# A change to a kernel

A Trainium2 kernel in raw Bass. Each change is traced through the code before it is run; then its result is given, and at the end why.

## The inputs

From the reference program:

~~~python
D_MODEL = 1024
BATCH = 1
SEQ = 1024
DEPTH = 1
CHUNK = 64
Q_BLOCK = 128
FOX_HEAD_DIM = 64
FOX_WIDTH = D_MODEL // 2
FOX_HEADS = FOX_WIDTH // FOX_HEAD_DIM
MLSTM_HEAD_DIM = 128
MLSTM_WIDTH = D_MODEL - FOX_WIDTH
MLSTM_HEADS = MLSTM_WIDTH // MLSTM_HEAD_DIM
MIX_WIDTH = FOX_WIDTH + MLSTM_WIDTH
CONV_WIDTH = 4
D_FF = 2816
N_MOD = 9
EPS = 1e-6
IN_SIZES = (FOX_WIDTH, FOX_WIDTH, FOX_WIDTH, FOX_HEADS,
            MLSTM_WIDTH, MLSTM_WIDTH, MLSTM_WIDTH, MLSTM_WIDTH, MLSTM_HEADS, MLSTM_HEADS)
IN_COLS = sum(IN_SIZES)
kernel_name = 'hymba_fox_mlstm_macaron_adaln'
_drawn_inputs = setup_inputs
def setup_inputs(seed: int = 0) -> dict:
    key = jax.random.key(seed)
    ks = jax.random.split(key, 20)
    f32 = jnp.float32
    def dense(k, shape, fan_in):
        return jax.random.normal(k, shape, f32) * fan_in ** -0.5
    def small(k, shape, s=0.02):
        return jax.random.normal(k, shape, f32) * s
    L = DEPTH
    return {
        'x': jax.random.normal(ks[0], (BATCH, SEQ, D_MODEL), f32),
        'c': jax.random.normal(ks[1], (BATCH, D_MODEL), f32),
        'w_ada': dense(ks[2], (L, D_MODEL, N_MOD * D_MODEL), D_MODEL),
        'b_ada': small(ks[3], (L, N_MOD * D_MODEL)),
        'w_ffn1_in': dense(ks[4], (L, D_MODEL, 2 * D_FF), D_MODEL),
        'w_ffn1_out': dense(ks[5], (L, D_FF, D_MODEL), D_FF),
        'w_mix_in': dense(ks[6], (L, D_MODEL, IN_COLS), D_MODEL),
        'b_fox_f': jnp.linspace(1.0, 5.0, FOX_HEADS, dtype=f32)[None] + small(ks[7], (L, FOX_HEADS), 0.1),
        'b_m_i': small(ks[8], (L, MLSTM_HEADS), 0.1),
        'b_m_f': jnp.linspace(3.0, 6.0, MLSTM_HEADS, dtype=f32)[None] + small(ks[9], (L, MLSTM_HEADS), 0.1),
        'w_conv': dense(ks[10], (L, CONV_WIDTH, 2 * MLSTM_WIDTH), CONV_WIDTH),
        'b_conv': small(ks[11], (L, 2 * MLSTM_WIDTH)),
        'g_mhn': 1.0 + small(ks[12], (L, MLSTM_WIDTH)),
        'w_mix_out': dense(ks[13], (L, MIX_WIDTH, D_MODEL), MIX_WIDTH),
        'w_ffn2_in': dense(ks[14], (L, D_MODEL, 2 * D_FF), D_MODEL),
        'w_ffn2_out': dense(ks[15], (L, D_FF, D_MODEL), D_FF),
        'g_final': 1.0 + small(ks[16], (D_MODEL,)),
    }
def setup_inputs(seed=0):
    import zlib
    import numpy as np
    out = dict(_drawn_inputs(seed))
    spreads = {}
    factors = {'b_m_i': 64.0, 'b_conv': 8.0, 'g_mhn': 24.86, 'g_final': 2.836}
    for name, (base, spread) in spreads.items():
        noise = np.random.default_rng([zlib.crc32(name.encode()), seed]).standard_normal(out[name].shape)
        drawn = base * np.exp(spread * noise) if base else spread * noise
        out[name] = jnp.asarray(drawn.astype(out[name].dtype))
    for name, factor in factors.items():
        out[name] = (out[name] * factor).astype(out[name].dtype)
    return out
~~~

## The kernel

This version passes the check below. Parts that the changes do not touch are left out, as marked.

~~~python
import math
from collections import namedtuple
from contextlib import ExitStack
import concourse.bass as bass
from concourse import mybir
F32 = mybir.dt.float32
F32R = mybir.dt.float32r
BF16 = mybir.dt.bfloat16
ALU = mybir.AluOpType
ACT = mybir.ActivationFunctionType
AX = mybir.AxisListType
P = 128
BANK = 512
EPS = 1e-6
NEG = -1e30
Part = namedtuple("Part", "sync gpsimd scalar vector tensor")
class Core:
    X, H_HI, H_LO = 0, 32, 64
# ... lines 19 to 28 left out
    def __init__(self, nc, ctx, x):
        self.nc, self.ctx, self.sems, self.spent = nc, ctx, [], []
        self.S, self.D = x.shape[1], x.shape[2]
        self.KD = self.D // P
        self.NS = self.S // P
        self.NH = self.S // BANK
# ... lines 35 to 39 left out
        self.h_hi = self.sb("h_hi", [P, self.KD, self.S], F32R)
        self.h_lo = self.sb("h_lo", [P, self.KD, self.S], F32R)
        self.bank = ctx.enter_context(nc.psum_tensor("bank", [P, 8, BANK], F32))
# ... lines 43 to 45 left out
    def at(self, name, shape, kb, dt=F32):
        return self.nc.alloc_sbuf_tensor_at(name, shape, dt, offset=self.origin + int(kb * 1024))
# ... lines 48 to 59 left out
class Norm:
    def __init__(self, core, tag, shift, scale1, junk, xn, first_bank, places=None, dve_tiles=(5, 7),
                 all_dve=False, columns=None):
        self.columns = columns
# ... lines 64 to 70 left out
        if columns is not None:
# ... lines 72 to 80 left out
    def load(self, sp, m):
        sp.dma_start(self.shift, self.c.mod(m)).then_inc(self.loaded, 16)
        sp.dma_start(self.scale1, self.c.mod(m + 1)).then_inc(self.loaded, 16)
        if self.columns is not None:
            shift = self.c.mod_rows[m * self.c.D:(m + 1) * self.c.D].rearrange("(k p) -> p k", p=P)
            with self.c.nc.allow_non_contiguous_dma(reason="the shift by feature, 8 columns"):
                sp.dma_start(self.columns, shift).then_inc(self.columns_loaded, 16)
    def by_column(self, t):
        return self.columns is not None and t >= 4
# ... lines 90 to 96 left out
    def inverse(self, pool, t, rest=EPS):
# ... lines 98 to 141 left out
    def keep_hi(self, act, t):
        for half in range(2):
# ... lines 144 to 149 left out
            for k in range(4):
                ins = act.activation(self._h(self.c.h_hi, t, half)[:, k, :], self._turned(t, half)[:, k, :], ACT.Identity,
                                     bias=self.columns[:, 4 * half + k:4 * half + k + 1])
            ins.then_inc(self.hi_done, 1)
    def keep_lo(self, dve, t):
        for half in range(2):
# ... lines 156 to 162 left out
            for k in range(4):
                ins = dve.scalar_tensor_tensor(h_lo[:, k, :], turned[:, k, :], self.columns[:, 4 * half + k:4 * half + k + 1],
# ... lines 165 to 209 left out
class HalvedInput:
    OF = {"p1": "b11", "p2": "b21", "p3": "b22", "p6": "t2", "p7": "t3", "p5": "t1", "p4": "t4"}
    OPS = tuple(OF.values())
    def __init__(self, core, tag):
        self.c = core
        at = lambda n, *a: core.at(f"{tag}_{n}", *a)
        self.raw = at("h_raw", [P, core.KD, core.S], core.H_LO)
# ... lines 217 to 239 left out
    def source(self, op, k):
        c = self.c
        return {"b11": self.t1_raw[:, k, :], "t1": self.t1_raw[:, k, :],
                "b21": self.t4_raw[:, k, :], "t4": self.t4_raw[:, k, :],
                "t2": self.t2_raw[:, k, :], "b12": self.raw[:, k, BANK:c.S], "t3": self.raw[:, k, BANK:c.S],
                "b22": self.raw[:, 4 + k, BANK:c.S]}[op]
# ... lines 246 to 265 left out
    def cut_lo(self, eng, op, after=None, ks=range(4)):
# ... lines 267 to 302 left out
class InWeights:
# ... lines 304 to 308 left out
    def __init__(self, core, tag, buf, w_in, first, plain=False):
        self.c, self.buf, self.first, self.plain = core, buf, first, plain
# ... lines 311 to 322 left out
    def before(self, b):
        return 0 if b == 0 else self.N * (b - self.skip) + 8 * self.skip
    def after(self, b, p, g):
        return self.before(b) + 2 * self.order(b).index(p) + g + 1
# ... lines 327 to 334 left out
        ks = slice(4 * half, 4 * half + 4)
# ... lines 336 to 376 left out
    def sum2(self, pool, b):
        for g in range(2):
            pool.wait_ge(self.lo_done, self.before(b) + 1 + g)
# ... lines 380 to 388 left out
    def cut_hi(self, act, b, m, freed=None):
        q, p = self.before(b) + m, self.order(b)[m // 2]
# ... lines 391 to 400 left out
    def cut_lo(self, pool, b, m):
        q = self.before(b) + m
# ... lines 403 to 422 left out
        at = [c.SMALL]
# ... lines 424 to 453 left out
class Start:
# ... lines 455 to 459 left out
    ROWS = (P, STEPS * TILES - P)
    CHANGED = ((0, 0, ALU.mult, 0.5), (0, 64, ALU.add, 1.0), (1, 32, ALU.add, 1.0), (1, 64, ALU.mult, 0.5))
    def __init__(self, core, x, c_vec, w_ada, b_ada, buf, halved):
        self.c, self.x, self.c_vec, self.w_ada, self.b_ada, self.hv = core, x, c_vec, w_ada, b_ada, halved
        D = core.D
# ... lines 465 to 480 left out
        self.b_turned, self.b_kept, self.c_act_done = s("b_turned"), s("b_kept"), s("c_act_done")
# ... lines 482 to 501 left out
    def load(self, sp, first_weights):
        KD, D = self.c.KD, self.c.D
# ... lines 504 to 507 left out
        columns = self.w_ada[0, :, 0:2 * D].rearrange("a (v h n) -> h a v n", v=2, h=2)
        def piece(half, k):
# ... lines 510 to 513 left out
            sp.dma_start(self.pieces[half][k].rearrange("p (v n) -> p v n", v=2), columns[half, k * P:(k + 1) * P])\
                .then_inc(self.piece_loaded[k], 16)
        for k in range(KD):
            piece(0, k)
        first_weights(0)
        for k in range(KD):
            piece(1, k)
# ... lines 521 to 534 left out
    def rest_part(self, rows, a):
        r0 = sum(self.ROWS[:a])
        return rows[2 * self.c.D + r0 * self.G:2 * self.c.D + (r0 + self.ROWS[a]) * self.G].rearrange("(r n) -> r n", n=self.G)
# ... lines 538 to 633 left out
    def pe_columns(self, pe, half, columns, vector, first, ks=range(4)):
        KD = self.c.KD
        for i in ks:
            for v in range(2):
                r, at = v * KD + half * KD // 2 + i, v * KD // 2 + i
                mm = pe.matmul(self.c.bank[:, self.COLS_BANK[half][i // 2], r:r + 1],
                               columns[:, at * P:(at + 1) * P], vector, start=(first and v == 0 and i % 2 == 0), stop=not first, skip_group_check=True)
# ... lines 641 to 643 left out
        first = k == self.BY_PE[half][0]
# ... lines 645 to 652 left out
    def dve_sum(self, dve, half, k):
        n = self.BY_DVE[half].index(k)
        self.wait_piece(dve, half, k)
        piece, acc, c_k = self.pieces[half][k], self.acc[half], self.c_act[:, k:k + 1]
        if n == 0:
            dve.tensor_scalar(acc, piece, c_k, None, ALU.mult).then_inc(self.summed, 1)
        elif half == 0 and k == self.BY_DVE[0][-1]:
            self.wait_summed(dve, half, self.BY_DVE[half][n - 1])
            for part in range(2):
                cut = lambda t: t.rearrange("p (v n) -> p v n", v=2)[:, :, part * 2 * P:(part + 1) * 2 * P]
                dve.scalar_tensor_tensor(cut(acc), cut(piece), c_k, cut(acc), ALU.mult, ALU.add).then_inc(self.summed, 1)
        else:
            self.wait_summed(dve, half, self.BY_DVE[half][n - 1])
            dve.scalar_tensor_tensor(acc, piece, c_k, acc, ALU.mult, ALU.add).then_inc(self.summed, 1)
# ... lines 667 to 685 left out
    def dve_modulate(self, dve, k):
        if k == 0:
            dve.wait_ge(self.kept_high, 4)
        KD, piece, made = self.c.KD, self.hv.source(("b11", "b21")[k // 4], k % 4), (self.h_b11, self.h_b21)[k // 4]
        dve.tensor_scalar(piece, piece, self.mcol[:, KD + k:KD + k + 1], self.mcol[:, k:k + 1],
                          ALU.mult, ALU.add).then_inc(made, 1)
    def act_modulate(self, act, op, k):
        tiles, half = (4, 0) if op == "b11" else (self.c.NS, ("b12", "b22").index(op))
        KD, r, piece = self.c.KD, 4 * half + k, self.hv.source(op, k)
# ... lines 695 to 697 left out
        act.activation(piece, piece, ACT.Identity, scale=self.mcol[:, KD + r:KD + r + 1],
                       bias=self.mcol[:, r:r + 1]).then_inc({"b11": self.h_b11, "b12": self.h_b12, "b22": self.h_b22}[op], 1)
    def dve_rest(self, dve, b, k):
        c, last = self.c.KD * (b - 1) + k, self.c.KD - 1
# ... lines 702 to 726 left out
    def dve_rows(self, dve):
        dve.wait_ge(self.rows_steps, 1)
        dve.wait_ge(self.small_loaded, 64)
        for a in range(2):
            rows = slice(0, self.ROWS[a])
            dve.tensor_tensor(self.rest_rows[rows, a, :], self.rows_bank(a), self.rest_bias[rows, a, :], ALU.add)\
# ... lines 733 to 792 left out
        for bank, i in ((4, U2), (6, U3)):
# ... lines 794 to 882 left out
class FfnOut:
    ORDER = ("p1", "p5", "p6", "p3", "p7", "p2", "p4")
    X = ("p1", "p6", "p7", "p4")
# ... lines 886 to 939 left out
    def sum_w(self, dve, n):
# ... lines 941 to 945 left out
        before = self.ORDER[self.ORDER.index(p) - 1] if p != "p7" else "p6"
        dve.wait_ge(self.lo_done, 2 * self.n_of(before if p != "p4" else "p7", j) + 2)
# ... lines 948 to 969 left out
        last = range(len(self.items) - self.BY_TILE, len(self.items))
# ... lines 971 to 985 left out
    def multiply_tile(self, pe, n, i):
        p, j = self.items[n]
        at = self.ORDER.index(p)
        bank = (4 if p in self.X else 0) + i
        if j == 0 and p not in ("p1", "p5"):
            before = max(k for k in range(at) if (self.ORDER[k] in self.X) == (p in self.X))
            pe.wait_ge(self.evicted, 4 * before + i + 1)
# ... lines 993 to 995 left out
        dst, first = self.c.bank[:, bank, :], j == 0 and p in self.FRESH
# ... lines 997 to 1000 left out
        at, d = self.ORDER.index(p), self.TARGET[p][1]
# ... lines 1002 to 1010 left out
        at, (h, d) = self.ORDER.index(p), self.TARGET[p]
# ... lines 1012 to 1029 left out
def ffn(core, tag, buf, halved, weights, w_out, spill, x_dram, gate_row, next_mod=None, g_final=None, out=None,
        start_in=None, after=None, lead=None):
    nc, KD, D, NS = core.nc, core.KD, core.D, core.NS
# ... lines 1033 to 1054 left out
    norm = Norm(core, tag + "n", buf.shift[:, :], buf.scale1[:, :], buf.junk[:, :], buf.xn, 0,
                (0, 1, 2, 3, 4, 5, 0, 1), dve_tiles=range(NS), all_dve=True,
                columns=buf.shift_columns[:, :] if next_mod is not None else None)
    if after:
        after.first_sems, after.last_sems = core.sems[:used_first], core.sems[used_first:]
# ... lines 1060 to 1072 left out
    def sync(sp):
# ... lines 1074 to 1085 left out
        for b in range(STEPS):
# ... lines 1087 to 1098 left out
            if b + 2 < STEPS:
                sp.wait_ge(weights.lo_done, weights.before(b + 1))
# ... lines 1101 to 1105 left out
            if b == LAST:
                sp.wait_ge(weights.lo_done, weights.before(STEPS))
# ... lines 1108 to 1118 left out
        sp.wait_ge(p_ready, weights.before(STEPS))
# ... lines 1120 to 1155 left out
    def gpsimd(pool):
# ... lines 1157 to 1177 left out
        for t in range(4):
            norm.inverse(pool, t)
# ... lines 1180 to 1186 left out
        for t in range(4, NS):
            if next_mod is not None:
                norm.inverse(pool, t)
            else:
                norm.inverse(pool, t, half_sums[:, t - 4:t - 3])
# ... lines 1192 to 1487 left out
    def tensor(pe):
        def product(b, m):
            q, g, p, e = weights.before(b) + m, m % 2, weights.order(b)[m // 2], b - FIRST
# ... lines 1491 to 1512 left out
            if lead and b == 0:
                lead.before(pe, p, g)
# ... lines 1515 to 1559 left out
class Chain:
    def __init__(self, eng, sem):
        self.eng, self.sem, self.base, self.done, self.per = eng, sem, 0, 0, 0
    def at(self, i):
        if isinstance(i, int) and i == 0:
            self.start, self.per = self.done, 0
        elif self.per == 0:
            self.per = self.done - self.start
        if not (isinstance(i, int) and i == 0):
            self.base, self.done = i * self.per, self.start
# ... lines 1570 to 1575 left out
class MixerStart:
    EARLY = 4
    GATES_BANK = (7, 2)
    def __init__(self, core, w_mix_in, b_fox_f, b_m_i, b_m_f, w_conv, b_conv, g_mhn):
        KD = core.KD
        FH, MH, TAPS = b_fox_f.shape[1], b_m_i.shape[1], w_conv.shape[1]
        NG = FH + 2 * MH
        self.core, self.biases, self.w_conv, self.b_conv, self.g_mhn = (core, (b_fox_f, b_m_i, b_m_f), w_conv,
                                                                        b_conv, g_mhn)
# ... lines 1585 to 1604 left out
    def w_load(self, sp, slot, c, src):
        if not (isinstance(c, int) and c == 0):
# ... lines 1607 to 1618 left out
    def load(self, sp):
# ... lines 1620 to 1622 left out
        for piece in range(2):
            self.w_load(sp, piece, 0, w_in[:, 2 * piece:2 * piece + 2, 2 * FW:3 * FW])
        with self.core.nc.allow_non_contiguous_dma(reason="16 gate columns"):
# ... lines 1626 to 1635 left out
        for piece in range(2, 4):
            self.w_load(sp, piece % 2, 1, w_in[:, 2 * piece:2 * piece + 2, 2 * FW:3 * FW])
# ... lines 1638 to 1646 left out
    def cut_lo(self, dve):
        for piece in range(2):
            dve.wait_ge(self.w_hi_done[piece], 1)
            dve.tensor_tensor(self.w_lo[:, piece, :], self.raw_w[:, piece, :], self.w_hi[:, piece, :].bitcast(F32),
                              ALU.subtract).then_inc(self.w_lo_done[piece], 1)
# ... lines 1652 to 1686 left out
def mixer(core, ms, w_mix_in, b_fox_f, b_m_i, b_m_f, w_conv, b_conv, g_mhn, w_mix_out,
          gate_row, x_spill):
    nc, KD, D, S, NS = core.nc, core.KD, core.D, core.S, core.NS
    FH, MH = b_fox_f.shape[1], b_m_i.shape[1]
# ... lines 1691 to 1693 left out
    PAIRS = FH // 2
# ... lines 1695 to 1704 left out
    gate_rows = nc.dram_tensor("gate_rows", (NR * S,), F32, kind="Internal").ap()
# ... lines 1706 to 1718 left out
    yT_fox = sb("yT_fox", [P, PAIRS, S])
# ... lines 1720 to 1723 left out
    neg_done, exp_done, ln_done = s("neg_done"), s("exp_done"), s("ln_done")
    logf_done = s("logf_done")
    sums_ready, rows_ready = s("sums_ready"), s("rows_ready")
    rows_turned, rows_kept, rows_stored = s("rows_turned"), s("rows_kept"), s("rows_stored")
    const_turned, const_kept = s("const_turned"), s("const_kept")
    dve_step, act_step, pool_step = s("dve_step"), s("act_step"), s("pool_step")
    v_ready, v_kept_even, v_kept_odd = s("v_ready"), s("v_kept_even"), s("v_kept_odd")
    fq_ready, fq_kept, fq_cut = s("fq_ready"), s("fq_kept"), s("fq_cut")
    cum_loaded, cum_masked = s("cum_loaded"), s("cum_masked")
    score_ready, logit_done, prob_done = s("score_ready"), s("logit_done"), s("prob_done")
# ... lines 1734 to 1739 stand in the diff
    max_done, args_done, weights_done = s("max_done"), s("args_done"), s("weights_done")
    conv_done, silu_done = s("conv_done"), s("silu_done")
    sig_done, sg_done = s("sig_done"), s("sg_done")
    kt_ready, kw_done = s("kt_ready"), s("kw_done")
    qk_ready, sp_done = s("qk_ready"), s("sp_done")
    u_ready, state_done = s("u_ready"), s("state_done")
    max_turned, max_kept = s("max_turned"), s("max_kept")
    late_mask_set = s("late_mask_set")
    num_ready, inter_kept, o_done = s("num_ready"), s("inter_kept"), s("o_done")
    sq_done, var_done, rpow_done = s("sq_done"), s("var_done"), s("rpow_done")
# ... lines 1750 to 1760 left out
    fq_hi, fq_lo = fsb("fq_hi", [P, S], F32R), fsb("fq_lo", [P, S], F32R)
    fk_hi, fk_lo = fsb("fk_hi", [P, S], F32R), fsb("fk_lo", [P, S], F32R)
    cum_bc = fsb("cum_bc", [P, 2, S])
    RP = 3
    prob = fsb("prob", [P, RP, S])
# ... lines 1766 to 1769 left out
    logf = esb("logf", [P, NS, NG])
    cum_in = esb("cum_in", [P, NS, NG])
    total = esb("total", [P, NS, NG])
    before = esb("before", [P, NS, FH])
    rows_in = esb("rows_in", [P, NR, NS])
    rows_out = esb("rows_out", [NR * NS, P])
    upper = esb("upper", [P, P])
    ones = esb("ones", [P, P])
    early.close()
    zrows = prob[:, 0, :]
# ... lines 1780 to 1786 stand in the diff
    fox.close()
    late = ExitStack()
    yT_ml = core.sb("mx_yT_ml", [P, MH, S], ctx=late)
    mo = core.sb("mx_mo", [P, S], ctx=late)
    ml = ExitStack()
    msb = lambda n, *a: core.sb(f"mx_{n}", *a, ctx=ml)
    v_ml = msb("v_ml", [P, NS, MH, V1])
    pre_q = msb("pre_q", [P, TAPS - 1 + S])
    pre_k = msb("pre_k", [P, TAPS - 1 + S])
    sg = msb("sg", [P, S])
    mqT = msb("mqT", [P, S])
    mkT = msb("mkT", [P, NS * V1])
    kw = msb("kw", [P, NS * V1])
    dec = msb("dec", [P, S])
# ... lines 1801 to 1808 left out
    yf_hi, yf_lo = core.at("mx_yf_hi", [P, PAIRS, BANK], 0, F32R), core.at("mx_yf_lo", [P, PAIRS, BANK], 8, F32R)
# ... lines 1810 to 1813 left out
    kw_c = kw[:, 0:S]
    C_V = (0, 0)
    C_F = (2, 2)
    C_MV = (2 + PAIRS, 2 + PAIRS)
    C_M = (4 + PAIRS, 4 + PAIRS)
# ... lines 1819 to 1826 left out
    def cut_y_lo(eng, k, done):
        eng.tensor_tensor(core.h_lo[:, k, BANK:S], yT_fox[:, k, BANK:S], core.h_hi[:, k, BANK:S].bitcast(F32),
# ... lines 1829 to 1835 left out
    def token_product(pe, k, t, bank=None):
# ... lines 1837 to 1840 left out
    def by_token(pe, c, ready, before, done_already, bank_of, ks=range(KD)):
        for k in ks:
# ... lines 1843 to 1845 left out
            for t in range(NS):
                if done_already(k, t):
                    continue
                before(k, t)
# ... lines 1850 to 1854 left out
    def by_feature(pe, dst, slot, half, ks=range(KD)):
        tok = slice(half * BANK, (half + 1) * BANK)
        for k in ks:
            cols = slice(k * P, (k + 1) * P)
            mm = three(pe, dst, w_hi[:, slot, cols], w_lo[:, slot, cols],
                       core.h_hi[:, k, tok], core.h_lo[:, k, tok], k == 0, k == KD - 1)
        return mm
    def repeat(eng, n, body):
        body(0, True, False)
        with eng.Fori(1, n - 1) as i:
            body(i, False, False)
        body(n - 1, False, True)
# ... lines 1867 to 1880 stand in the diff
    def sync(sp):
        sp.wait_ge(recycled, 1)
        for slot, col in ((0, COL_Q), (1, COL_K)):
            w_load(sp, slot, C_F[slot], w_in[:, :, col:col + P])
        sp.wait_ge(rows_kept, 2)
        sp.dma_start(gate_rows.rearrange("(r n) -> r n", n=P), rows_out[:, :]).then_inc(rows_stored, 16)
# ... lines 1887 to 1897 stand in the diff
            for e in range(2):
                sp.dma_start(rinv_bc[e * HD:(e + 1) * HD, :],
                             rinv_rows[bass.ds(before * (2 * S) + e * S, S)].partition_broadcast(HD)).then_inc(rinv_loaded, 16)
        def fox_loads(p, first, last):
            if not first:
                sp.wait_ge(logit_done, p * PER)
            sp.dma_start(cum_bc[:, :, :], gate_rows[bass.ds(p * (2 * S), 2 * S)]
                         .rearrange("(e s) -> e s", e=2).partition_broadcast(P)).then_inc(cum_loaded, 16)
# ... lines 1906 to 1912 stand in the diff
                    sp.dma_start(x_spill[t * P:(t + 1) * P, :], core.xres[:, t, :]).then_inc(x_spilled, 16)
        for p in range(PAIRS):
# ... lines 1915 to 1920 stand in the diff
            w_load(sp, *head_w(m), w_in[:, :, col:col + P])
        for m in range(3):
            head_load(m)
        for h in range(MH):
            if h < MH - 1:
                head_load(3 * h + 3)
            else:
                for n in range(2, 4):
                    w_load(sp, n % 2, C_O[n % 2], w_out[:, 2 * n:2 * n + 2, 0:BANK])
            if h == 0:
                sp.wait_ge(y_done, PAIRS * NS)
            else:
                sp.wait_ge(num_ready, h * 3)
            sp.dma_start(dec[:, :], gate_rows[(FH + h) * S:(FH + h + 1) * S].partition_broadcast(P))\
# ... lines 1935 to 1944 left out
        sp.wait_ge(yf_done, PAIRS)
        for src, dst in ((yf_hi, core.h_hi), (yf_lo, core.h_lo)):
            sp.dma_start(dst[:, 0:PAIRS, 0:BANK].bitcast(F32), src[:, :, :].bitcast(F32)).then_inc(yf_moved, 16)
# ... lines 1948 to 1951 left out
    def gpsimd(pool):
# ... lines 1953 to 1963 left out
        def mask_block(p, q):
# ... lines 1965 to 1967 left out
            else:
                pool.wait_ge(logit_done, p * PER + 2 * q)
            pool.tensor_tensor(cols, cols, mask_m[:, :].unsqueeze(1).to_broadcast([P, 2, P]), ALU.subtract)\
                .then_inc(cum_masked, 1)
        def divide(pairs):
            part = yT_fox[:, bass.ds(pairs + -1, 1), :].rearrange("p a s -> p (a s)")
            pool.wait_ge(y_done, pairs * NS)
            pool.wait_ge(rinv_loaded, pairs * 32)
# ... lines 1976 to 1983 left out
        repeat(pool, PAIRS, fox_cut)
        for piece in range(2, 4):
            w_cut_lo(pool, piece % 2, C_MV[0] + piece // 2)
        for m in range(3):
            w_cut_lo(pool, *head_w(m))
        def gate_wo(piece):
            w = wo_raw[:, piece, :].rearrange("p (k n) -> p k n", k=2)
            pool.tensor_tensor(w, w, gate_0[:, :].unsqueeze(1).to_broadcast([P, 2, BANK]), ALU.mult)\
                .then_inc(wo_gated, 1)
        def cut_wo(piece):
            pool.wait_ge(wo_hi_done, piece + 1)
            pool.tensor_tensor(wo_lo[:, piece, :], wo_raw[:, piece, :], wo_hi[:, piece, :].bitcast(F32),
# ... lines 1996 to 2000 left out
        divide(PAIRS)
# ... lines 2002 to 2005 left out
        for h in range(MH):
# ... lines 2007 to 2023 left out
            if h == MH - 1:
                pool.wait_ge(sp_done, MH * 2)
                for k in range(PAIRS):
# ... lines 2027 to 2033 left out
    def scalar(act):
# ... lines 2035 to 2043 left out
        act.activation(flat(zneg), flat(zneg), ACT.Ln, bias=1.0).then_inc(ln_done, 1)
        w_cut_hi(act, 0, 1, freed=(w_used[0], 1))
        w_cut_hi(act, 1, 1, freed=(w_used[1], 1))
        w_cut_hi(act, 0, C_F[0], freed=(w_used[0], 2))
        for t in range(0, NS, 2):
            act.wait_ge(v_ready, t + 1)
            act.copy(v_fox[:, t, :], ms.values_bank(t)).then_inc(v_kept_even, 1)
        w_cut_hi(act, 1, C_F[1], freed=(v_ready, NS))
        def keep_qk(p, g):
            half = slice((g % 2) * BANK, (g % 2 + 1) * BANK)
            act.wait_ge(fq_ready, p * 4 + (QK_ORDER.index(g) + 1))
# ... lines 2055 to 2060 stand in the diff
        def exp_rows(p, n):
            w = (BLOCK[n] + 1) * P
            act.wait_ge(logit_done, p * PER + (n + 1))
            rows = prob[:, n % RP, 0:w]
            act.activation(rows, rows, ACT.Exp, bias=low[:, n:n + 1], scale=-1.0,
                           accum_out=rowsum[:, n:n + 1]).then_inc(prob_done, 1)
        def keep_pt(p, n, first):
            w = min((BLOCK[n] + 1) * P, BANK)
            act.wait_ge(pt_ready, p * PER + (n + 1))
            if not (first and n < 4):
                act.wait_ge(pv_ready, p * NS + (n // 2 - 1))
            act.copy(pt_of(n, 0, w), turned_bank(n, 0)[:, 0:w]).then_inc(pt_act, 1)
        def fox_body(p, first, last):
            for q in range(1, NS + 1):
                if not last and q < NS and q - 1 in STEP_OF:
                    keep_qk(p + 1, STEP_OF[q - 1])
# ... lines 2077 to 2086 left out
                else:
                    keep_pt(p, 2 * q - 1, first)
                    if not last:
                        keep_qk(p + 1, STEP_OF[q - 1])
# ... lines 2091 to 2095 left out
        repeat(act, PAIRS, fox_body)
# ... lines 2097 to 2099 left out
        act.wait_ge(y_done, PAIRS * NS)
# ... lines 2101 to 2118 left out
        def keep_ml_hi(h):
            act.copy(core.h_hi[:, PAIRS + h, :], yT_ml[:, h, :]).then_inc(ml_hi, 1)
        def ml_body(h, first, last):
            link.at(h)
            bias = lambda c: consts[:, bass.ds(h + (TAPS * 2 * MH + c), 1)]
# ... lines 2124 to 2139 left out
            for i, buf in ((1, mkT[:, 0:S]), (0, mqT[:, :])):
# ... lines 2141 to 2148 left out
            if h == 1:
                act.wait_ge(x_spilled, NS * 16)
                act.wait_ge(y_divided, PAIRS)
                for k in range(PAIRS):
                    act.copy(yf_hi[:, k, :], yT_fox[:, k, 0:BANK]).then_inc(yf_hi_done, 1)
            if h == 2:
                for piece in range(2):
                    act.wait_ge(wo_gated, piece + 1)
                    act.copy(wo_hi[:, piece, :], wo_raw[:, piece, :]).then_inc(wo_hi_done, 1)
            if last:
                act.wait_ge(x_ready, MH * X_PER)
                for k in range(PAIRS):
                    act.copy(core.h_hi[:, k, BANK:S], yT_fox[:, k, BANK:S]).then_inc(y_hi, 1)
# ... lines 2162 to 2189 left out
    def vector(dve):
# ... lines 2191 to 2207 left out
        for piece in range(2):
            w_cut_lo(dve, piece, C_V[piece] + 1)
# ... lines 2210 to 2216 left out
        link(dve.memset(before[:, 0, :], 0.0))
        for t in range(1, NS):
            link(dve.tensor_tensor(before[:, t, :], before[:, t - 1, :], total[:, t - 1, 0:FH], ALU.add))
        link(dve.tensor_tensor(rows_in[:, 0:FH, :], gates(cum_in, 0, FH), gates(before, 0, FH), ALU.add))
# ... lines 2221 to 2225 left out
        def cut_qk(p, g):
            half = slice((g % 2) * BANK, (g % 2 + 1) * BANK)
            hi, lo = ((fq_hi, fq_lo), (fk_hi, fk_lo))[g // 2]
            dve.wait_ge(fq_kept, p * 4 + (QK_ORDER.index(g) + 1))
            dve.scalar_tensor_tensor(lo[:, half], qk_bank(p, g), (-float(HD) ** -0.5, 1.0)[g // 2],
                                     hi[:, half].bitcast(F32), ALU.mult, ALU.subtract).then_inc(fq_cut, 1)
        cut_qk(0, QK_ORDER[0])
        dve.wait_ge(rows_turned, 1)
        dve.tensor_copy(rows_out[:, :], core.bank[0:NR * NS, 6, 0:P]).then_inc(rows_kept, 1)
        dve.wait_ge(rows_kept, 1)
        mlstm_rows = rows_out[FH * NS:, :]
        dve.tensor_tensor_scan(mlstm_rows, mlstm_rows, mlstm_rows, NEG, ALU.max, ALU.max).then_inc(rows_kept, 1)
        for g in QK_ORDER[1:3]:
            cut_qk(0, g)
        def logits(p, n, first):
# ... lines 2241 to 2243 left out
            dve.wait_ge(score_ready, p * PER + (n + 1))
            if not (first and n < RP):
                dve.wait_ge(pt_ready, p * PER + (n - RP + 1))
# ... lines 2247 to 2250 left out
                                     cum_bc[:, HEAD[n], 0:w], 1.0, 3e38, ALU.add, ALU.min,
                                     low[:, n:n + 1]).then_inc(logit_done, 1)
        def keep_pt(p, n, first):
            w = (BLOCK[n] + 1) * P
            if w <= BANK:
                return
            dve.wait_ge(pt_ready, p * PER + (n + 1))
            if not (first and n < 4):
                dve.wait_ge(pv_ready, p * NS + (n // 2 - 1))
            dve.tensor_copy(pt_of(n, BANK, w), core.bank[:, 5, 0:w - BANK]).then_inc(pt_dve, 1)
# ... lines 2261 to 2267 stand in the diff
            i = BLOCK[2 * q]
            dve.tensor_copy(yT_fox[:, bass.ds(p, 1), i * P:(i + 1) * P].rearrange("p a s -> p (a s)"),
                            core.bank[:, 6 + q % 2, 0:P]).then_inc(y_done, 1)
        def fox_body(p, first, last):
            link.at(p)
            for q in range(1, NS + 1):
                if not last and q < NS and q - 1 in STEP_OF:
                    cut_qk(p + 1, STEP_OF[q - 1])
                if q < NS:
                    logits(p, 2 * q, first)
                keep_pt(p, 2 * q - 2, first)
                if q < NS:
                    logits(p, 2 * q + 1, first)
                invert(p, q - 1, first)
                keep_pt(p, 2 * q - 1, first)
                if q == 1:
                    cut_qk(p, 0)
                if q == NS and not last:
# ... lines 2286 to 2291 stand in the diff
                logits(p + 1, 1, False)
        logits(0, 0, True)
# ... lines 2294 to 2299 stand in the diff
        link(dve.memset(v_ml[:, :, :, P:V1], 1.0))
        link(dve.memset(pre_q[:, 0:TAPS - 1], 0.0))
        link(dve.memset(pre_k[:, 0:TAPS - 1], 0.0))
        link(dve.memset(mst[:, 0:1], 0.0))
        for t in range(1, NS, 2):
            dve.wait_ge(v_ready, NS + t + 1)
            dve.tensor_copy(v_ml[:, t, :, 0:P], core.bank[:, t, :].rearrange("p (h v) -> p h v", v=P))\
                .then_inc(v_kept_odd, 1)
        chunks = lambda t: t.rearrange("p (c s) -> p c s", s=P)
        def keep_y(h, banks):
            for half in range(2):
                dve.wait_ge(ybt_ready, h * 2 + (half + 1))
                cols = slice(half * BANK, (half + 1) * BANK)
                dve.tensor_tensor(yT_ml[:, bass.ds(h, 1), cols].rearrange("p a s -> p (a s)"),
                                  core.bank[:, banks[half], :], sg[:, cols], ALU.mult)\
                    .then_inc(ybt_kept, 1)
        def ml_body(h, first, last):
# ... lines 2317 to 2319 left out
            head = lambda t: t[:, bass.ds(h, 1), :].rearrange("p a c -> p (a c)")
# ... lines 2321 to 2340 left out
            for i, src, dst in ((1, pre_k, mkT[:, 0:S]), (0, pre_q, mqT[:, :])):
                dve.wait_ge(x_kept, h * X_PER + (4 - 2 * i))
                for w in range(TAPS):
                    tap = consts[:, bass.ds(h + (w * 2 * MH + i * MH), 1)]
                    if w == 0:
                        link(dve.tensor_scalar(dst, src[:, 0:S], tap, None, ALU.mult))
                    elif w < TAPS - 1:
                        link(dve.scalar_tensor_tensor(dst, src[:, w:w + S], tap, dst, ALU.mult, ALU.add))
                    elif not (last and i == 0):
                        dve.scalar_tensor_tensor(dst, src[:, w:w + S], tap, dst, ALU.mult, ALU.add)\
                            .then_inc(conv_done, 1)
                    else:
                        for a in range(0, S, BANK):
                            dve.scalar_tensor_tensor(dst[:, a:a + BANK], src[:, w + a:w + a + BANK], tap,
                                                     dst[:, a:a + BANK], ALU.mult, ALU.add).then_inc(conv_done, 1)
            def gain_on_gate():
                dve.wait_ge(sig_done, h + 1)
                dve.tensor_scalar(sg[:, :], sg[:, :], consts[:, bass.ds(h + (TAPS + 1) * 2 * MH, 1)], None,
# ... lines 2359 to 2415 left out
            if last:
                for half in range(2):
                    cols = slice(half * BANK, (half + 1) * BANK)
                    dve.wait_ge(ml_hi, 1)
                    dve.tensor_tensor(core.h_lo[:, PAIRS, cols], yT_ml[:, 0, cols],
                                      core.h_hi[:, PAIRS, cols].bitcast(F32), ALU.subtract).then_inc(ml_lo, 1)
# ... lines 2422 to 2425 left out
    def tensor(pe):
# ... lines 2427 to 2435 left out
        pe.wait_ge(zrow_kept, 2)
        for t in range(NS):
            mm = pe.transpose(core.bank[:, 3, t * 2 * NG:(t + 1) * 2 * NG], zrows[0:2 * NG, t * P:(t + 1) * P],
                              core.ident[0:2 * NG, 0:2 * NG])
        mm.then_inc(z_ready, 1)
        early_values(6, range(2))
        pe.wait_ge(z_done, 2)
        pe.wait_ge(const_kept, 1)
        early_values(7, range(2)).then_inc(w_used[0], 1)
        early_values(3, range(2, 4))
        early_values(6, range(2, 4))
# ... lines 2447 to 2455 stand in the diff
                mm.then_inc(fq_ready, 1)
        def project_q0(p, first, ks):
            if ks[0] == 0 and not first:
                pe.wait_ge(y_done, p * NS)
            mm = by_feature(pe, qk_bank(p, 0), 0, 0, ks)
            if ks[-1] == KD - 1:
                mm.then_inc(fq_ready, 1)
        pe.wait_ge(v_kept_odd, 3)
        project_qk(0, 1, range(2))
        pe.wait_ge(logf_done, 1)
        pe.wait_ge(pool_set, 1)
        pe.wait_ge(v_kept_even, NS // 2)
        pe.wait_ge(v_kept_odd, NS // 2)
        flat = lambda t: t[:, :, :].rearrange("p k n -> p (k n)")
        pe.matmul(core.bank[:, 4, 0:NS * NG], upper[:, :], flat(logf), start=True, stop=True)
# ... lines 2471 to 2495 stand in the diff
                        mm = pe.matmul(core.bank[:, 2 * e + b, 0:k2 - k0], left[heads[e], rows],
                                       right[heads[e], k0:k2], start=(m == 0), stop=(m == 2))
                        if m == 2 and k1 == w:
                            mm.then_inc(score_ready, 1)
        def turn_prob(p, n, first):
            i = BLOCK[n]
            pe.wait_ge(prob_done, p * PER + (n + 1))
            if n >= 1:
                pe.wait_ge(pt_act, p * PER + (n if n <= SHORT else n - 1))
                if n <= SHORT + 1:
                    pe.wait_ge(pt_dve, p * LONG[-1] + LONG[n - 1])
            elif not first:
                pe.wait_ge(pt_act, p * PER)
# ... lines 2509 to 2512 left out
        def values(p, q, first):
            i, bank = BLOCK[2 * q], core.bank[:, 6 + q % 2, :]
            pe.wait_ge(pt_act, p * PER + (2 * q + 2))
# ... lines 2516 to 2519 left out
            if q == 1:
                pe.wait_ge(fq_cut, p * 4 + 4)
            for j in range(i + 1):
                for e in range(2):
                    mm = pe.matmul(bank[e * HD:(e + 1) * HD, 0:P], v_fox[:, j, bass.ds(p * (2 * HD) + e * HD, HD)],
# ... lines 2525 to 2530 left out
        def fox_body(p, first, last):
            project_q0(p, first, range(2 if first else 0, KD - 2))
            for q in range(1, NS):
# ... lines 2534 to 2544 left out
                if q in STEP_OF and not last:
                    if STEP_OF[q] % 2:
                        pe.wait_ge(logit_done, p * PER + NS)
                    project_qk(p + 1, STEP_OF[q], range(KD) if q < NS - 1 else range(KD // 2))
                if last and q >= NS - 2:
                    first_mv(1, range(2) if q == NS - 2 else range(2, 4))
            turn_prob(p, PER - 2, first)
            if last:
                first_mv(3, range(2))
            turn_prob(p, PER - 1, first)
            if last:
                first_mv(3, range(2, 4))
            if not last:
                project_qk(p + 1, STEP_OF[NS - 1], range(KD // 2, KD))
# ... lines 2559 to 2565 left out
        for p in range(PAIRS):
            fox_body(p, p == 0, p == PAIRS - 1)
        def mv_waits(k, t):
            if k == 0 and t in (0, 4):
                if t == 0:
                    pe.wait_ge(logit_done, PAIRS * PER)
                else:
                    pe.wait_ge(y_done, PAIRS * NS)
        by_token(pe, C_MV, v_ready, mv_waits, lambda k, t: k < 4 and t in (1, 3), lambda t: core.bank[:, t, :])
        def project(h, g, ks=range(KD)):
# ... lines 2576 to 2631 left out
        def out_fox_late(t, ks=range(PAIRS)):
# ... lines 2633 to 2637 left out
        def ml_body(h, first, last):
# ... lines 2639 to 2670 left out
            for j in range(NS - 1):
# ... lines 2672 to 2675 left out
                mm = pe.matmul(core.bank[:, 4 + j // 3, (j % 3) * V1:(j % 3 + 1) * V1], kw_c[:, c_of(j)],
                               v_ml[:, j, bass.ds(h, 1), :].rearrange("p a v -> p (a v)"),
# ... lines 2678 to 2687 left out
            for r in range(3):
# ... lines 2689 to 2693 left out
                for j in range(3 * r, min(3 * r + 3, NS)):
                    cols = slice((j % 3) * V1, (j % 3 + 1) * V1)
                    pe.matmul(core.bank[:, num_b, cols], dec[:, c_of(j)],
                              v_ml[:, j, bass.ds(h, 1), :].rearrange("p a v -> p (a v)"),
# ... lines 2698 to 2722 left out
class OutProjection:
# ... lines 2724 to 2749 left out
    def at(self, n):
        return n % 2, self.C_O[n % 2] + n // 2 - 1
    def sync(self, sp):
        ms, NS = self.ms, self.c.NS
# ... lines 2754 to 2782 left out
    def gpsimd(self, pool):
        ms, norm, weights, NS = self.ms, self.norm, self.weights, self.c.NS
# ... lines 2785 to 2793 left out
        for t in range(NS):
            if t >= 1:
                norm.add_shift(pool, t - 1)
            norm.inverse(pool, t)
# ... lines 2798 to 2809 left out
        ms, norm, NS, KD = self.ms, self.norm, self.c.NS, self.c.KD
# ... lines 2811 to 2834 left out
        norm, NS, KD = self.norm, self.c.NS, self.c.KD
# ... lines 2836 to 2867 left out
        c, ms, NS, KD = self.c, self.ms, self.c.NS, self.c.KD
# ... lines 2869 to 2913 left out
    def before(self, pe, p, g):
        NS, norm, made = self.c.NS, self.norm, self.hv.made
# ... lines 2916 to 2923 left out
def gate_out(ms, eng, gate, n, C_O):
    slot, c, dh = n % 2, C_O[n % 2] + n // 2 - 1, n // 4
    eng.wait_ge(ms.w_loaded[slot], 16 * (c + 1))
    piece = ms.raw_w[:, slot, :].rearrange("p (k n) -> p k n", k=2)
    cols = gate[:, dh * BANK:(dh + 1) * BANK]
    return eng.tensor_tensor(piece, piece, cols.unsqueeze(1).to_broadcast([P, 2, BANK]), ALU.mult)
# ... lines 2930 to 2951 left out
def program(nc, x, c, w_ada, b_ada, w_ffn1_in, w_ffn1_out, w_mix_in, b_fox_f, b_m_i, b_m_f,
            w_conv, b_conv, g_mhn, w_mix_out, w_ffn2_in, w_ffn2_out, g_final, out):
    with ExitStack() as ctx:
        core = Core(nc, ctx, x)
# ... lines 2956 to 2958 left out
        x_spill = nc.dram_tensor("x_spill", (core.S, core.D), F32, kind="Internal").ap()
# ... lines 2960 to 2991 left out
~~~

## The check

Each version is built for the chip and then run in the instruction-level simulator with its race detector on. The run must end, and the outputs must be finite and agree with the reference within bounds. A version can fail by a data race, a semaphore race, a deadlock, NaN or inf, wrong values, a read of memory that it has not written, or a refusal by the build. The simulator fills memory that was never written with NaN and refuses most reads of bytes that still belong to an earlier tile. The race detector takes semaphore waits and drains, with what follows from them, as order. Queue order serves between TensorE's matmuls and transposes, except in the row-tile case below; on another engine it does not order a compute instruction's write after an earlier compute instruction's read, whatever the distance. It also counts as data races, when nothing orders them, two engines on one PSUM bank and 32-partition quadrant, reads included; two matmuls from different row tiles of one tiling mode into one bank and quadrant; and two Pool instructions in which different Q7 cores both read or both write the same 16 partitions, the cores being counted from each operand's start partition. A wait on an engine's compute instruction covers its earlier compute instructions. Most reads of SBUF or PSUM bytes last written under another tensor's name are refused, padding included.

## Change 1, to the kernel above

~~~diff
--- before.py
+++ after.py
@@ -1734,6 +1734,7 @@
     pt_ready, pt_act, pt_dve = s("pt_ready"), s("pt_act"), s("pt_dve")
     pv_ready, y_done = s("pv_ready"), s("y_done")
     rinv_made, rinv_stored, rinv_loaded = s("rinv_made"), s("rinv_stored"), s("rinv_loaded")
+    rinv_set, rinv_turned = s("rinv_set"), s("rinv_turned")
     y_divided = s("y_divided")
     x_ready, x_kept = s("x_ready"), s("x_kept")
     b_loaded = s("b_loaded")
@@ -1780,7 +1781,9 @@
     probT = fsb("probT", [P, 4 * S - 2 * P])
     low = fsb("low", [P, 4 * NS])
     rowsum = fsb("rowsum", [P, 2 * NS])
-    rinv = core.at("mx_rinv", [P, PAIRS, 2 * NS], 120)
+    TURN = 32
+    rinv = core.at("mx_rinv", [P, TURN], 120)
+    rinv_rows_in = core.at("mx_rinv_rows_in", [P, TURN], 120.5)
     rinv_bc = core.at("mx_rinv_bc", [P, S], 16)
     rinv_rows = nc.dram_tensor("rinv_rows", (PAIRS * 2 * S,), F32, kind="Internal").ap()
     wait_tile = fsb("wait_tile", [P, 2 * NS])
@@ -1867,14 +1870,14 @@
     PER = 2 * NS
     HEAD = [n % 2 for n in range(PER)]
     BLOCK = [NS - 1 - n // 2 for n in range(PER)]
-    STEP_OF = {5: 1, 6: 3, 7: 2}
-    QK_ORDER = (1, 3, 2, 0)
+    STEP_OF = {5: 1, 6: 2, 7: 3}
+    QK_ORDER = (1, 2, 3, 0)
     SHORT = PER // 2
     def pt_of(n, lo, hi):
         at = n % 2 * S if n // 2 % 2 == 0 else 2 * S + n % 2 * (S - P)
         return probT[:, at + lo:at + hi]
     def qk_bank(p, g):
-        return core.bank[:, (7, 1, 1, 3)[g], :]
+        return core.bank[:, (7, 1, 3, 1)[g], :]
     def turned_bank(n, part):
         return core.bank[:, 4 + part if (BLOCK[n] + 1) * P > BANK else 4 + n % 2, :]
     LONG = [sum((BLOCK[m] + 1) * P > BANK for m in range(n + 1)) for n in range(PER)]
@@ -1887,11 +1890,11 @@
         sp.wait_ge(rows_stored, 16)
         def spread_inverse(pairs):
             before = pairs - 1
-            sp.wait_ge(rinv_made, pairs * NS)
-            with nc.allow_non_contiguous_dma(reason="inverse sums by token, 16 columns"):
-                sp.dma_start(rinv_rows[bass.ds(before * (2 * S), 2 * S)].rearrange("(n t) -> t n", t=P),
-                             rinv[:, bass.ds(before, 1), :].rearrange("p a n -> p (a n)")).then_inc(rinv_stored, 16)
-            sp.wait_ge(rinv_stored, pairs * 16)
+            sp.wait_ge(rinv_turned, pairs)
+            rows = rinv_rows[bass.ds(before * (2 * S), 2 * S)].rearrange("(n t) -> n t", t=P)
+            for at in range(0, P, TURN):
+                sp.dma_start(rows[:, at:at + TURN], rinv_rows_in[at:at + 2 * NS, :]).then_inc(rinv_stored, 16)
+            sp.wait_ge(rinv_stored, pairs * (P // TURN * 16))
             sp.wait_ge(x_spilled, NS * 16)
             if pairs > 1:
                 sp.wait_ge(y_divided, pairs - 1)
@@ -1906,7 +1909,7 @@
             if not last:
                 for slot, col in ((0, COL_Q), (1, COL_K)):
                     w_load(sp, slot, p + (C_F[slot] + 1), w_in[:, :, bass.ds(p * P + (col + P), P)])
-            if not first:
+            if not first and not last:
                 spread_inverse(p)
             if first:
                 for t in range(NS):
@@ -1915,6 +1918,8 @@
             fox_loads(p, p == 0, p == PAIRS - 1)
         for piece in range(4):
             w_load(sp, piece % 2, C_MV[0] + piece // 2, w_in[:, 2 * piece:2 * piece + 2, COL_MV:COL_MV + MW])
+            if piece == 1:
+                spread_inverse(PAIRS - 1)
         spread_inverse(PAIRS)
         def head_load(m):
             col = m // 3 * P + (COL_MK, COL_MQ, COL_MO)[m % 3]
@@ -2055,6 +2060,8 @@
             if g < 2:
                 act.mul(fq_hi[:, half], qk_bank(p, g), -float(HD) ** -0.5).then_inc(fq_kept, 1)
             else:
+                if g == 2 and not (isinstance(p, int) and p == 0):
+                    act.wait_ge(score_ready, p * PER)
                 act.copy(fk_hi[:, half], qk_bank(p, g)).then_inc(fq_kept, 1)
         for g in QK_ORDER[0:3]:
             keep_qk(0, g)
@@ -2261,7 +2268,9 @@
         def invert(p, q, first):
             dve.wait_ge(prob_done, p * PER + (2 * q + 2))
             i = BLOCK[2 * q]
-            inverse = rinv[:, bass.ds(p, 1), :].rearrange("p a (e i) -> p (a e) i", e=2)[:, :, i:i + 1]
+            inverse = rinv[:, 0:2 * NS].rearrange("p (e i) -> p e i", e=2)[:, :, i:i + 1]
+            if q == 0 and not first:
+                dve.wait_ge(rinv_turned, p)
             dve.reciprocal(inverse, rowsum[:, 2 * q:2 * q + 2].unsqueeze(2)).then_inc(rinv_made, 1)
         def keep_y_fox(p, q):
             dve.wait_ge(pv_ready, p * NS + (q + 1))
@@ -2286,6 +2295,10 @@
                     cut_qk(p + 1, STEP_OF[q - 1])
                 if q > 1:
                     keep_y_fox(p, q - 2)
+            dve.wait_ge(rinv_made, p * NS + NS)
+            if not first:
+                dve.wait_ge(rinv_stored, p * (P // TURN * 16))
+            dve.transpose(rinv_rows_in[:, :], rinv[:, :]).then_inc(rinv_turned, 1)
             keep_y_fox(p, NS - 1)
             if not last:
                 logits(p + 1, 0, False)
@@ -2294,6 +2307,8 @@
         logits(0, 1, True)
         dve.wait_ge(max_turned, 1)
         dve.tensor_copy(m_max[:, :], max_turned_bank[:, FH * NS:]).then_inc(max_kept, 1)
+        dve.memset(rinv[:, :], 0.0).then_inc(rinv_set, 1)
+        dve.wait_ge(rinv_set, 1)
         repeat(dve, PAIRS, fox_body)
         link.leave(PAIRS)
         dve.wait_ge(y_done, PAIRS * NS)
@@ -2447,9 +2462,9 @@
         early_values(7, range(2, 4)).then_inc(w_used[1], 1)
         by_token(pe, C_V, v_ready, lambda k, t: None, lambda k, t: False, ms.values_bank, range(ms.EARLY, KD))
         def project_qk(p, g, ks=range(KD)):
-            if g % 2:
+            if g in (1, 2):
                 pe.wait_ge(w_lo_done[g // 2], p + (C_F[g // 2] + 1))
-            if g == 2 and ks[0] == 0:
+            if g == 3 and ks[0] == 0:
                 pe.wait_ge(fq_cut, p * 4 + 1)
             mm = by_feature(pe, qk_bank(p, g), g // 2, g % 2, ks)
             if ks[-1] == KD - 1:
@@ -2471,25 +2486,25 @@
         pe.matmul(core.bank[:, 5, 0:NS * NG], ones[:, :], flat(logf), start=True, stop=True)\
             .then_inc(sums_ready, 1)
         project_qk(0, 1, range(2, KD))
-        project_qk(0, 3)
+        project_qk(0, 2)
         pe.wait_ge(rows_ready, 1)
         pe.transpose(core.bank[0:NR * NS, 6, 0:P], rows_in[:, :, :].rearrange("p r t -> p (r t)"),
                      core.ident[:, :]).then_inc(rows_turned, 1)
-        project_qk(0, 2)
+        project_qk(0, 3)
         def scores(p, q, first):
             i = BLOCK[2 * q]
             w, rows = (i + 1) * P, slice(i * P, (i + 1) * P)
             heads = [slice(e * HD, (e + 1) * HD) for e in range(2)]
-            if q == 0:
-                pe.wait_ge(fq_cut, p * 4 + 3)
-                if first:
-                    pe.wait_ge(rows_kept, 2)
+            if q == 0 and first:
+                pe.wait_ge(rows_kept, 2)
             if BLOCK[2 * q] == NS // 2 - 1:
                 pe.wait_ge(fq_cut, p * 4 + 4)
             if not (first and q == 0):
                 pe.wait_ge(logit_done, p * PER + 2 * q)
             for b in range((w + BANK - 1) // BANK):
                 k0, k1 = b * BANK, min((b + 1) * BANK, w)
+                if q == 0:
+                    pe.wait_ge(fq_cut, p * 4 + (2 + b))
                 k2 = max(k1, k0 + 2 * P)
                 for m, (left, right) in enumerate(((fq_hi, fk_hi), (fq_hi, fk_lo), (fq_lo, fk_hi))):
                     for e in range(2):
~~~

### Trace

1. The diff, in order.
 - New semaphores `rinv_set`, `rinv_turned`.
 - `rinv` becomes [128,32] at 120 KiB; new `rinv_rows_in` [128,32] at 120.5 KiB.
 - `STEP_OF` and `QK_ORDER` exchange g=2 and g=3; `qk_bank` becomes (7,1,3,1).
 - `spread_inverse` waits on `rinv_turned` and issues four row DMAs (64 counts per pair).
 - The spread for pair count 3 moves behind the first two mv weight loads.
 - ACT gains a `score_ready` wait before it keeps g=2.
 - `invert` uses one shared tile and waits on `rinv_turned`.
 - The DVE transposes at the end of each body; a memset precedes the loop.
 - PE waits in `project_qk` and `scores` change, and so does the start-up projection order.

2. Space and names. `rinv` takes 128 bytes where 256 stood. `rinv_rows_in` takes 120.5 to 120.625 KiB. The other tenants of that half KiB are in left-out lines, so no overlap is shown. The tile's bytes are all written by the DVE transpose before the DMAs read them.

3. Does the transpose give the right rows? The Trainium skill's VectorE page says the DVE transposes independent 32x32 blocks. With a [128,32] tile, block b gives `rinv_rows_in[32b+n, j] = rinv[32b+j, n]`. The DMA for at=32b reads rows 32b..32b+15 into `rows[0:16, 32b:32b+32]`, so row n, token 32b+j receives `rinv[32b+j, n]`. Column n is e*8+i, and the old "(n t)" order is kept. The reader takes `before*2S + e*S`, which is n=8e. Values agree. Columns 16..31 are unused, but the transpose reads them; `dve.memset(rinv[:, :], 0.0)` wrote them.

4. Is `rinv` ordered on the DVE? Memset, then wait `rinv_set` 1, then the reciprocals. Body p makes 8 increments (q-1 = 0..7), and the transpose waits `p*8+8`: 8, 16, 32 for p=0, 1, 3. In body 1 the first reciprocal waits `rinv_turned` 1, incremented by transpose 0. Later ones follow that wait. RAW, WAR and WAW all close.

5. Is `rinv_rows_in` ordered? Transpose p>0 waits `rinv_stored` p*64. Pair 0's four DMAs give 64, and SP waits `pairs*64` before reading DRAM back and before any next set. Each wait is for the full sum of all in-flight DMAs, so the shared-semaphore warning of the DMA page does not bite. Transpose 1 can start only after 64. The DMA starts only after `rinv_turned`. DRAM slices differ per pair.

6. Can that new DVE wait deadlock? For p=1 it needs the DMAs in `fox_loads(1)`, behind `logit_done` 16, the pair-2 weight loads and `rinv_turned` 1; all come earlier than the end of body 1. For p=2 likewise, with an earlier `y_divided` wait only for load counts already served. For p=3 it needs 192, issued after mv pieces 0 and 1. By the counts C_MV=6=C_F+4, those loads need raw slots released by the pair-3 weights, which are projected during body 2. The DMAs stand before `sp.wait_ge(y_divided, 2)`. Pool's divide for pair count 3 waits `rinv_loaded` 96, which needs only `y_divided` 2 and `rinv_turned` 3. mv pieces 2 and 3 follow. `spread_inverse(4)` waits `rinv_turned` 4, from the end of body 3. No cycle appears.

7. PSUM banks of the new projection order. In body p, g=1 goes to bank 1 at q=5, g=2 to bank 3 at q=6, g=3 to bank 1 at q=7. Is bank 3 free at q=6, where `STEP_OF[6] % 2` is 0 and adds no wait? PE already waited `logit_done` p*16+8 at q=5. Banks 1 and 3 hold only b=1 scores, for blocks 7 to 4, n=0..7. That one wait frees both. g=3 waits `fq_cut` (p+1)*4+1, the cut of g=1, which itself waits for ACT's keep. Bank 1 is free of both readers.

8. Start-up: g=1 to bank 1, g=2 to bank 3 (where g=3 stood in the same place), then g=3 to bank 1 behind `fq_cut` 1. The DVE cuts g=1 before it waits `rows_turned`, so that wait can be met. The waits on `fq_ready` and `fq_kept` use `QK_ORDER.index` plus 1, giving 2 for g=2 and 3 for g=3 throughout. The weight waits cover g=1 (slot 0) and g=2 (slot 1), the first use of each slot.

9. Operand hazards. g=2 writes `fk_hi[:,0:512]`, which scores q=7 of the old pair still read (k2 widens to 256 columns). PE projects g=2 at q=6, before those scores, so `fq_ready` alone would not cover them. ACT waits `score_ready` (p+1)*16, which includes n=15. For the int case p+1=1 the wait is present; only pair 0's start-up skips it. DVE's `fk_lo` write waits `fq_kept` and inherits this order. g=3 writes columns 512 and up, last read at q=3. g=1 writes query rows 512 and up, also last read at q=3.

10. Does the new ACT wait close a cycle? ACT keeps g=2 at the start of q=7. It needs scores(7), whose wait is `logit_done` p*16+14. Logits 12 and 13 run in DVE body q=6, before `cut_qk(p+1,2)` at q=7. Logits 13 needs `pt_ready` for turn 10, which needs exp rows 10, due at q=5. PE's last turns 14 and 15 stand after the loop, so q=7 holds turns 12 and 13. If scores(7) came behind turn 12 and exp 12 behind the keep, a cycle would form. The order is in left-out lines on both engines, and a look-ahead loop with `logits(p, 2*q)` at the start of DVE's q points to scores first. No printed line shows the cycle.

11. Scores(p+1, 0). For b=0 PE waits `fq_cut` +2: g=1 gives query rows 896..1023, g=2 gives key columns 0..511. It writes banks 0 and 2. For b=1 it waits +3: g=3 gives keys 512..1023 and drains bank 1; bank 3 drained with g=2. The DVE cuts g=3 at q=8, before `logits(p+1,0)`, so the wait is met. The two row tiles write different banks, 2e+b. For pair 0 the rows wait on `rows_kept` 2 remains.

12. Weighing. No printed line yields a fault. The riskiest access is ACT's early overwrite of `fk_hi[:,0:512]`, closed by `act.wait_ge(score_ready, p * PER)`. The transpose buffer is closed by `rinv_turned` and `rinv_stored`. Remaining doubt lies in the unseen instruction order around q=7 and the neighbours of 120.5 KiB. The forecast is a pass.

Verdict before the run: it passes the check (chance of passing: 82 in 100).

### Result

The version passed the check. It also gave the right result on a Trainium2 chip.

## Why change 1 passed

A near version failed with a data race:

~~~text
RaceCondition: Single-core race (core 0)
WRITE(mx_fk_hi) without proper synchronization with prior op READ(mx_fk_hi) which is PE instruction #3537, but this WRITE is only synchronized with PE instructions through #3532.
Prior Instruction I-14612 :  PE Matmult out=[dt.float32@bank_set:[[4096, 128], [1, 256]]] in=[dt.float32r@mx_fk_hi_set:[[1024, 64], [1, 256]], dt.float32r@mx_fq_lo_set:[[1024, 64], [1, 128]]] start_tensor_calc=False stop_tensor_calc=True tile_size=(64, 128) tile_position=(0, 0)  update:S[ada_loaded6]++1
[cut]
~~~

From that version to this one (the hunks that bear on the fault; 5 others are left out):

~~~diff
--- before.py
+++ after.py
@@ -2061,4 +2061,6 @@
                 act.mul(fq_hi[:, half], qk_bank(p, g), -float(HD) ** -0.5).then_inc(fq_kept, 1)
             else:
+                if g == 2 and not (isinstance(p, int) and p == 0):
+                    act.wait_ge(score_ready, p * PER)
                 act.copy(fk_hi[:, half], qk_bank(p, g)).then_inc(fq_kept, 1)
         for g in QK_ORDER[0:3]:
~~~

The place most easily broken is the early keep of the next pair's g=2. The change moves g=2 to `STEP_OF[6]`, so ACT runs `act.copy(fk_hi[:, half], qk_bank(p, g))` on columns 0 to 511 at its q=7. The old pair's scores of block 0 still read `fk_hi` there; `k2 = max(k1, k0 + 2 * P)` makes that 256 columns. `fq_ready` covers PE only up to the projection. The line that keeps it right is `act.wait_ge(score_ready, p * PER)`: called with p+1 it waits for 16(p+1), two increments for each of eight q, so every score of the old pair has completed. The DVE's `fk_lo` write follows through `fq_kept`.

The near version lacks this wait. Its message names a WRITE of `mx_fk_hi` against the read by PE instruction #3537, ordered only through #3532. The prior Matmult reads 64 partitions by 256 columns of `mx_fk_hi` with `mx_fq_lo`: the m=2 term of a short block, likely block 0. The message does not print the writing instruction; the only printed line that writes `fk_hi` is this ACT copy. The deciding rule, that a wait covers PE only up to the instruction waited on, is in the message. Five other hunks differ and are not printed; the printed one adds exactly the missing wait ahead of the write of `fk_hi`.

The trace in hindsight. The forecast was right. Step 9 decided it, naming both the overwrite and its wait. Step 6 errs three times. Its "with an earlier `y_divided` wait" for p=2 is false: `spread_inverse(1)` has no such wait, and in `spread_inverse(2)` the wait for `y_divided` 1 stands behind the four row DMAs, so those DMAs do not depend on it. "released by the pair-3 weights, which are projected during body 2" is false for g=0: `project_q0` for pair 3 runs in body 3. "needs only `y_divided` 2 and `rinv_turned` 3" omits `rinv_stored` 192 and `x_spilled` 128; neither makes a cycle. Steps 9 and 10 place PE's g=2 projection and turns against scores(7) through left-out lines, and step 2 leaves the neighbours of 120.5 KiB unseen. The pass settles that no cycle at q=7 and no refused or racing overlap there occurs in the simulator. The chip run gave the right result.

To carry over. When a projection for the next pair is moved earlier, ahead of the old pair's last matmul that reads the columns to be overwritten, widened reads included, check that the engine overwriting its operand tile waits for that matmul, and not only for the projection's own semaphore.
